# A change to a kernel

A Trainium2 kernel in Tile. Each change is traced through the code before it is run; then its result is given, and at the end why.

## The inputs

From the reference program:

~~~python
D_MODEL = 1024
BATCH = 1
SEQ = 2048
DEPTH = 1
GLA_HEADS = 4
GLA_DK = 64
GLA_DV = 128
GLA_QK_WIDTH = GLA_HEADS * GLA_DK
GLA_WIDTH = GLA_HEADS * GLA_DV
GATE_RANK = 16
GATE_NORMALIZER = 16.0
CHUNK = 64
CONV_WIDTH = D_MODEL // 2
CONV_GROUPS = 8
CONV_K = 3
MIX_WIDTH = GLA_WIDTH + CONV_WIDTH
D_FF = int(math.ceil(8 * D_MODEL / 3 / 256) * 256)
NORM_EPS = 1e-6
COL_Q = GLA_QK_WIDTH
COL_K = GLA_QK_WIDTH
COL_V = GLA_WIDTH
COL_G = GLA_WIDTH
COL_A = GATE_RANK
COL_CB = CONV_WIDTH
COL_CC = CONV_WIDTH
COL_CH = CONV_WIDTH
IN_COLS = COL_Q + COL_K + COL_V + COL_G + COL_A + COL_CB + COL_CC + COL_CH
kernel_name = "hymba_gla_shortconv_block"
_drawn_inputs = setup_inputs
def setup_inputs(seed: int = 0) -> dict:
    key = jax.random.key(seed)
    ks = jax.random.split(key, 16)
    f32 = jnp.float32
    n = lambda k, shape, scale: (jax.random.normal(k, shape, f32) * scale)
    return {
        "x": n(ks[0], (BATCH, SEQ, D_MODEL), 1.0),
        "norm1_g": 1.0 + n(ks[1], (DEPTH, D_MODEL), 0.02),
        "w_in": n(ks[2], (DEPTH, D_MODEL, IN_COLS), D_MODEL ** -0.5),
        "w_gate_up": n(ks[3], (DEPTH, GATE_RANK, GLA_QK_WIDTH), GATE_RANK ** -0.5),
        "b_gate": n(ks[4], (DEPTH, GLA_QK_WIDTH), 0.01),
        "gla_norm_g": 1.0 + n(ks[5], (DEPTH, GLA_DV), 0.02),
        "conv_w": n(ks[6], (DEPTH, CONV_K, CONV_WIDTH), CONV_K ** -0.5),
        "w_out": n(ks[7], (DEPTH, MIX_WIDTH, D_MODEL), MIX_WIDTH ** -0.5),
        "norm2_g": 1.0 + n(ks[8], (DEPTH, D_MODEL), 0.02),
        "w_ffn_gate": n(ks[9], (DEPTH, D_MODEL, D_FF), D_MODEL ** -0.5),
        "w_ffn_up": n(ks[10], (DEPTH, D_MODEL, D_FF), D_MODEL ** -0.5),
        "w_ffn_down": n(ks[11], (DEPTH, D_FF, D_MODEL), D_FF ** -0.5),
        "norm_f_g": 1.0 + n(ks[12], (D_MODEL,), 0.02),
    }
def setup_inputs(seed=0):
    import zlib
    import numpy as np
    out = dict(_drawn_inputs(seed))
    spreads = {}
    factors = {'b_gate': 8.0, 'gla_norm_g': 6.834, 'norm2_g': 4.98, 'norm_f_g': 2.887}
    for name, (base, spread) in spreads.items():
        noise = np.random.default_rng([zlib.crc32(name.encode()), seed]).standard_normal(out[name].shape)
        drawn = base * np.exp(spread * noise) if base else spread * noise
        out[name] = __import__('jax').numpy.asarray(drawn.astype(out[name].dtype))
    for name, factor in factors.items():
        out[name] = (out[name] * factor).astype(out[name].dtype)
    return out
~~~

## The kernel

This version passes the check below. Parts that the changes do not touch are left out, as marked.

~~~python
# ... lines 1 to 5 stand in the diff
from concourse import mybir
from concourse._compat import with_exitstack
from concourse.masks import make_identity
F32 = mybir.dt.float32
F32R = mybir.dt.float32r
U32 = mybir.dt.uint32
I32 = mybir.dt.int32
AF = mybir.ActivationFunctionType
ALU = mybir.AluOpType
PSUM = bass.MemoryType.PSUM
DRAM = bass.MemoryType.DRAM
P = 128
D = 1024
SEQ = 2048
PB = 512
NB = SEQ // PB
KD = D // P
PT = PB // P
HEADS = 4
# ... lines 25 to 27 left out
LAST_GROUP = GROUPS[-1]
EARLY = 7
EPS = 1e-6
PRODUCTS = [
    ("A11", "B11"), ("S1", "T1"), ("S2", "T2"), ("A12", "B21"),
    ("S3", "T3"), ("S4", "B22"), ("A22", "T4"),
# ... lines 34 to 36 left out
C_G1, C_G2, C_GF, C_BG, C_GN, C_CW = 0, 8, 16, 24, 26, 27
N_SMALL = 39
@with_exitstack
def tile_hymba_block(ctx, tc, x, xt, win, wa, wgu, wout, wffn, wdown, wdown_first, small, out):
    nc = tc.nc
    act, dve, pool, pe = nc.scalar, nc.vector, nc.gpsimd, nc.tensor
    def pool_of(name, bufs, **kw):
        return ctx.enter_context(tc.tile_pool(name=name, bufs=bufs, **kw))
    const = pool_of("const", 1)
    opp = pool_of("opp", 28)
    rawp = pool_of("rawp", 2)
    wqp = pool_of("wqp", 4)
    tp = pool_of("tp", 9)
    tiny = pool_of("tiny", 2)
# ... lines 51 to 53 left out
    mixer = mixing.enter_context(tc.tile_pool(name="mixer", bufs=1))
    mtiny = mixing.enter_context(tc.tile_pool(name="mtiny", bufs=2))
    bx = [mixing.enter_context(tc.tile_pool(name="bx", bufs=11)), None]
    ident = const.tile([P, P], F32, name="ident")
    make_identity(nc, ident)
    ones = const.tile([P, P], F32, name="ones")
# ... lines 60 to 76 left out
    carry = mixer.tile([P, HEADS, P], F32, name="carry")
# ... lines 78 to 86 left out
    s_kq, s_d, s_v, s_g = scratch("sk", 4), scratch("sd", 2), scratch("sv", 4), scratch("sg", 4)
# ... lines 88 to 90 left out
    s_act = [
        [
            {
                n: made_ahead(f"sa{half}_{m}_{n}", n)
                for n in ("B11", "B12", "B21", "B22", "T1", "T2", "T3", "T4")
# ... lines 96 to 98 left out
        for half in range(2)
    ]
    s_h2 = {n: [dram.tile([P, PB], F32, name=f"sf{n}_{k}") for k in range(4)] for n in LATER}
    s_h2p = {
        n: [made_ahead(f"sh{n}_{k}", n) for k in range(4)] for _, n in PRODUCTS
    }
    s_h1 = {
        n: [made_ahead(f"si{n}_{k}", n) for k in range(4)] for _, n in PRODUCTS
    }
    def col(c):
        return sml[:, c : c + 1]
    def bank(name="mm"):
        return ps.tile([P, PB], F32, name=name, tag="mm")
    def tt(name):
        return tp.tile([P, PB], F32, name=name, tag="t")
    def bt(name, shape=(P, PB)):
        return bx[0].tile(list(shape), F32, name=name, tag="b")
    def load(dst, src):
        return nc.sync.dma_start(dst, src)
    def store(dst, src):
# ... lines 119 to 132 stand in the diff
    def rsqrt(y, v, l, y0):
        act.activation(l, v, AF.Ln)
        e = act.activation(y0, l, AF.Exp, scale=-0.5)
        newton(y, v, l, y0)
        return e
    def newton(y, v, l, y0):
        dve.tensor_tensor(l, y0, y0, ALU.mult)
        dve.scalar_tensor_tensor(l, l, -0.5, v, ALU.mult, ALU.mult)
        dve.scalar_tensor_tensor(y, l, 1.5, y0, ALU.add, ALU.mult)
    def column_rstd(ssq, n, rb=None):
        rb = ssq if rb is None else rb
        tot = bank("tot")
        pe.matmul(tot[:], ones[:], ssq[:], start=True, stop=True)
        finish_rstd(rb, tot, n)
        return rb
    def position_rstd(n, *sums, into=()):
        s, rb = bank("rs"), bank("rb_ps")
        tot, v, l = [s[:, i * PT : (i + 1) * PT] for i in range(3)]
        y = tiny.tile([P, PT], F32, name="py", tag="py")[:]
        for t in range(PT):
            for i, ssq in enumerate(sums):
# ... lines 154 to 157 left out
        dve.tensor_scalar(v, tot, 1.0 / n, EPS, ALU.mult, ALU.add)
        rsqrt_by_exponent(v, l, y)
        rep = bt("rep", (P, PT, P))
# ... lines 161 to 163 left out
        for dst in (rb, *into):
# ... lines 165 to 167 left out
    def rsqrt_by_exponent(v, l, y):
        li = l.bitcast(I32)
        dve.tensor_scalar(li, v.bitcast(I32), 1, None, ALU.arith_shift_right)
        dve.tensor_scalar(y.bitcast(I32), li, -1, 0x5F3759DF, ALU.mult, ALU.add)
        for _ in range(3):
            dve.tensor_tensor(l, v, y, ALU.mult)
            dve.scalar_tensor_tensor(l, l, -0.5, y, ALU.mult, ALU.mult)
            dve.scalar_tensor_tensor(y, l, 1.5, y, ALU.add, ALU.mult)
    last_rep = []
    def finish_rstd(v, tot, n, rb=None):
        l, y0 = bt("l"), bt("y0")
# ... lines 179 to 191 left out
    def tick():
        pace[0] += 1
        if pace[0] % 2 == 0 or hurry:
            step()
        elif ahead and pace[0] % 4 == 1:
            next(ahead[0], None)
    def in_turn(one, *others):
        for other in others:
            for _ in other:
                yield
                if next(one, True) is None:
                    yield
        yield from one
# ... lines 205 to 207 left out
    def pause(n):
        for _ in range(n):
            yield
# ... lines 211 to 217 left out
    def no_operands():
        return {b: [] for _, b in PRODUCTS}
    def combine(src, g, rb, put):
        order = [kj for k in range(4) for kj in ((k, 0), (k, 1), (k + 4, 1), (k + 4, 0))]
        ahead = deque()
        def fetch():
            if order:
                k, j = order.pop(0)
                h = bt("h")
                load(h[:], src(k, j))
                ahead.append((k, j, h))
        def quad():
            k, j, h = ahead.popleft()
            fetch()
            return scaled(col(g + k), rb[j], h)
        fetch()
        fetch()
        for k in range(4):
            b11 = quad()
            put("B11", k, b11)
            yield
            b12, t1 = quad(), bt("t1")
            pool.tensor_tensor(t1[:], b12[:], b11[:], ALU.subtract)
            put("T1", k, t1)
            yield
            b22 = quad()
            pool.tensor_tensor(t1[:], b22[:], t1[:], ALU.subtract)
            put("T2", k, t1)
            yield
            pool.tensor_tensor(b12[:], b22[:], b12[:], ALU.subtract)
            put("T3", k, b12)
            yield
            b21 = quad()
            put("B21", k, b21)
            yield
            pool.tensor_tensor(t1[:], b21[:], t1[:], ALU.subtract)
            put("T4", k, t1)
# ... lines 255 to 331 stand in the diff
        if halves:
            h = halves.pop()
        else:
            h = wqp.tile([P, 2, PB], F32R, name="wq", tag="wq")
            if n == PB // 2:
# ... lines 337 to 342 stand in the diff
        raw = rawp.tile([P, 4 * PB], F32, name="raw", tag="raw")[:, 0 : 4 * n]
# ... lines 344 to 351 stand in the diff
        w = {"A11": weight_quarter(a11)}
        pool.tensor_tensor(s1, a21, a22, ALU.add)
# ... lines 354 to 365 stand in the diff
        n = len(op)
        c = slice(k * P, (k + 1) * P)
        wh, wl = w[:, 0, c], w[:, 1, c]
        xh, xl = op[k][:, 0, :], op[k][:, 1, :]
# ... lines 370 to 377 stand in the diff
                split(y[:], o[:, 0, :], o[:, 1, :])
        unsplit.clear()
        def mul(i, o=None):
            first = o is None
            o = bank() if first else o
            n, m = PRODUCTS[i]
            for k in range(len(ops[m])):
                product_step(o, w[n], ops[m], k, first)
            tick()
            return o
        def plus(t, o):
            dve.tensor_tensor(t[:], o[:], t[:], ALU.add)
            return t
        def copied(name, o, at):
            if onto is not None:
                return plus(onto[at], o)
            t = tt(name) if into is None else into[at]
            last_out[:] = [act.activation(t[:], o[:], AF.Copy)]
            return t
        oa = mul(0)
        c11 = copied("c11", oa, (0, 0))
        ob = mul(1)
        c22 = copied("c22", ob, (1, 1))
        mul(2, oa)
        c12 = copied("c12", oa, (0, 1))
        plus(c11, mul(3))
        mul(4, oa)
        plus(c22, oa)
        mul(5, ob)
        plus(c12, ob)
        mul(6, oa)
        if into is not None or onto is not None:
            copied("c21", oa, (1, 0))
        return [(0, 0, c11, False), (1, 1, c22, False), (0, 1, c12, False), (1, 0, oa, True)]
    def settled(c, in_psum):
        if not in_psum:
            return c
        s = tt("c11")
        act.activation(s[:], c[:], AF.Copy)
        return s
    last_silu = []
    def silu(c, in_psum):
        s = tt("sg") if in_psum else c
        last_silu[:] = [act.activation(s[:], c[:], AF.Silu)]
        return s
    def row_stats(b):
        ssq = mtiny.tile([P, PT, 2], F32, name="ssq", tag="ssq")
        def fetch(t):
            xs = [bt("xn") for _ in range(2)]
            for e, xn in enumerate(xs):
                r0 = b * PB + t * P
                load(xn[:], x[r0 : r0 + P, e * PB : (e + 1) * PB])
            return xs
        nxt = fetch(0)
        yield
        for t in range(PT):
            xs = nxt
            if t + 1 < PT:
                nxt = fetch(t + 1)
            with behind(last_out or unit_splits):
                for e, xn in enumerate(xs):
                    act.activation(xn[:], xn[:], AF.Square, accum_out=ssq[:, t, e : e + 1])
# ... lines 440 to 513 stand in the diff
        load(raw[:], wa)
# ... lines 515 to 533 stand in the diff
                store(s_h1[n][k][:], h[:])
                return
            hi, lo = [bx[0].tile([P, PB], F32R, name=e, tag="b") for e in ("hi", "lo")]
            split(h[:], hi[:], lo[:])
# ... lines 538 to 544 stand in the diff
        ops = no_operands()
        for _, n in PRODUCTS:
            ops[n] = [(load_whole if n in WHOLE else load_pair)(p) for p in src[n]]
        return ops
    def load_whole(src):
        o = opp.tile([P, 2, PB], F32R, name="op", tag="op")
        load(o[:, 1, :].bitcast(F32), src[:])
        split(o[:, 1, :].bitcast(F32), o[:, 0, :], o[:, 1, :])
        return o
    def load_pair(src):
        o = opp.tile([P, 2, PB], F32R, name="op", tag="op")
        load(o[:].bitcast(F32), src[:])
        return o
    def second_factor():
        low = slice(64, 96)
        factor = carry.rearrange("p h c -> p (h c)")
        with tc.issue_after(last_hi[0].ins):
            act.activation(wgu_sb[:], factor[0:96, 0:256], AF.Copy)
        dve.tensor_tensor(
            wgu_sb[low, :], factor[low, 0:256], wgu_sb[low, :].bitcast(F32), ALU.subtract
        )
        dve.memset(carry[:], 0.0)
    def gate(half, ops):
        a = bank("a_ps")
        names = "B11", "T1", "B21", "B22"
        for n in names:
            for k in range(4):
                q = {"B11": 3 * k + 1, "T1": 3 * k, "B21": 2 * k + 13, "B22": 2 * k + 12}[n]
                w = wa_sb[:, 32 * q : 32 * q + P]
                for e in range(2):
                    pe.matmul(
                        a[:], w, ops[n][k][:, e, :], start=(n, k, e) == ("B11", 0, 0),
                        stop=n == "B22" and k == 3 and e == 1, skip_group_check=True,
                    )
        stacks = []
        if half == 0:
            second_factor()
        for j in range(2):
            stack = bx[0].tile([96, PB], F32R, name="a_sb", tag="b")
            r, low = [slice(32 * n, 32 * n + 32) for n in (j, 1 - j)]
            act.activation(stack[r, :], a[r, :], AF.Copy)
            act.activation(stack[64:96, :], a[r, :], AF.Copy)
            dve.tensor_tensor(stack[low, :], a[r, :], stack[r, :].bitcast(F32), ALU.subtract)
            stacks.append(stack)
        yield
        for j in range(2):
            small = decays[2 * half + j] = [
                mtiny.tile([P, 2, PT], F32, name=n, tag=n, bufs=4) for n in ("em", "dn", "el")
            ]
            for i in range(2):
                z = bank("z")
                pe.matmul(
                    z[:], wgu_sb[:, i * P : (i + 1) * P], stacks[j][:], start=True, stop=True
                )
                forget_gate(2 * half + j, i, z, *small)
                yield
    def forget_gate(b, i, z, em, dn, el):
        bg = col(C_BG + i)
        t1, t2 = bt("g1"), bt("g2")
        act.activation(t1[:], z[:], AF.Abs, bias=bg)
        dve.tensor_scalar(t2[:], z[:], bg, 0.0, ALU.add, ALU.min)
        act.activation(t1[:], t1[:], AF.Exp, scale=-1.0)
        act.activation(t1[:], t1[:], AF.Ln, bias=one_t)
        dve.tensor_tensor(t2[:], t2[:], t1[:], ALU.subtract)
        for t in range(PT):
            s = slice(t * P, (t + 1) * P)
            dve.tensor_tensor_scan(t1[:, s], ones[:], t2[:, s], 0.0, ALU.mult, ALU.add)
        bs = t1.rearrange("p (a b) -> p a b", b=P)
        dd = t2.rearrange("p (a b) -> p a b", b=P)
        act.activation(em[:, i, :], bs[:, :, 63], AF.Exp, scale=1.0 / 16.0)
        dve.tensor_tensor(dd, bs, bs[:, :, 63:64].to_broadcast([P, PT, P]), ALU.subtract)
# ... lines 616 to 637 stand in the diff
            for r, j, c, p in next(units):
                store(s_g[2 * half + j][i0 + r][:], silu(c, p)[:])
        background.append(gla_half(half))
        for i0 in (0, 2):
            cc = {(r, j): settled(c, p) for r, j, c, p in next(units)}
            ch = {(r, j): c for r, j, c, _ in next(units)}
            for r in range(2):
                i = i0 + r
                left = halo[:, i, :]
                for j in range(2):
                    s = tp.tile([P, PB + 2], F32, name="u", tag="t")
                    dve.tensor_tensor(s[:, 2:], ch[r, j][:], cc[r, j][:], ALU.mult)
                    act.activation(s[:, 0:2], left, AF.Copy)
                    left = s[:, PB : PB + 2]
                    y = cc[r, j]
                    act.activation(y[:], s[:, 0:PB], AF.Copy, scale=col(C_CW + i))
                    for n in (1, 2):
                        dve.scalar_tensor_tensor(
                            y[:], s[:, n : n + PB], col(C_CW + 4 * n + i), y[:], ALU.mult, ALU.add
                        )
                if half == 0:
                    act.activation(halo[:, i, :], left, AF.Copy)
            for r, j, c, _ in next(units):
                y = cc[r, j]
                dve.tensor_tensor(y[:], c[:], y[:], ALU.mult)
                hi = tp.tile([P, PB], F32R, name="hi", tag="t")
                split(y[:], hi[:], y[:].bitcast(F32R))
                dst = s_mix[2 * half + j][i0 + r]
                store(dst[:, 0, :], hi[:].bitcast(F32))
                store(dst[:, 1, :], y[:])
    def gla_half(half):
        chunks = [(b, t) for b in (2 * half, 2 * half + 1) for t in range(PT)]
        with tc.issue_after(last_silu[0].ins):
            tables = act.preload_act_table_set("natural_log_exp_and_others")
# ... lines 672 to 689 left out
    done = set()
# ... lines 691 to 693 left out
        for dst, src in ((kq, s_kq[b]), (e[:, 2:4, :], s_d[b]), (vt, s_v[b]), (g, s_g[b])):
# ... lines 695 to 726 left out
    def gla_outputs(b, t, kq, kt, v, g):
        first = b == 0 and t == 0
        _, dn, el = decays[b]
# ... lines 730 to 734 left out
        if b < NB - 1 or t < PT - 1:
# ... lines 736 to 742 left out
            for i in range(2):
                last = el[:, i, t : t + 1]
# ... lines 745 to 752 left out
        ssq, l, y0 = [mtiny.tile([P, HEADS], F32, name=n, tag=n) for n in ("hsq", "hl", "hy")]
# ... lines 754 to 771 left out
        raw = rawp.tile([P, 4, PB], F32, name="raw", tag="raw")
# ... lines 773 to 788 left out
    def out_proj(half, ops, ahead=None, rest=None):
        ssq = []
# ... lines 791 to 828 left out
        for _ in range(6):
            yield
        rb = []
# ... lines 832 to 850 left out
        for _ in range(4):
# ... lines 852 to 865 left out
        rb = []
# ... lines 867 to 877 left out
        ops, loads = no_operands(), raw_loads[-2]
        for _, n in PRODUCTS:
# ... lines 880 to 914 left out
    def ffn_down(half):
# ... lines 916 to 918 left out
        for u, m0 in enumerate(GROUPS):
# ... lines 920 to 935 left out
            for d0 in range(0, KD, 2):
                src = wdown[4 * u - 4 + d0 // 2] if u else wdown_first[d0 // 2]
# ... lines 938 to 957 left out
                onto = {(r, j): y[d0 + r, j] for r in range(2) for j in range(2)}
                unit(src, ops, onto=onto, raw=None if d0 else raw)
                for r, j in ((0, 0), (1, 1), (0, 1), (1, 0)):
                    yy = onto[r, j]
# ... lines 962 to 970 left out
    def finish_later(half):
        for j in range(2):
            ssq = tiny.tile([P, PB], F32, name="ssx0", tag="ssx0", bufs=1)
# ... lines 974 to 979 left out
            rb = position_rstd(D, ssq)
# ... lines 981 to 986 left out
    def last_unit(src, ops, b12, y, ssq):
        raw = raw_weights(src)
        w = [weight_quarter(raw[:, i, :]) for i in (0, 1, 3, 2)]
        columns = (ops["B11"], ops["B21"]), (b12, ops["B22"])
        def gain(d, j):
# ... lines 992 to 999 left out
        def factors(j):
            v, y0 = [tiny.tile([P, PT], F32, name="py", tag="py") for _ in range(2)]
# ... lines 1002 to 1004 left out
            rep = bt("rep", (P, PT, P))
# ... lines 1006 to 1008 left out
        def spread(j, rep):
            rb = bank("rb_ps")
            for t in range(PT):
                turned = pe.transpose(rb[:, t * P : (t + 1) * P], rep[:, t, :], ident[:])
            act.activation(ssq[j][:], rb[:], AF.Copy)
            return rb, turned
        def scale(j, d, rb):
            eng, by = (dve, rb) if rb is not None else (pool, ssq[j])
# ... lines 1017 to 1021 left out
        with tc.issue_after(gained.ins):
            tables = act.preload_act_table_set("natural_log_exp_and_others")
        q = {}
        for j in range(2):
            for r in range(2):
                o = bank()
                for i in range(2):
                    with ExitStack() as stack:
                        if j or r or i:
                            stack.enter_context(tc.issue_after(done.ins))
                        if j and r and i:
                            rb, done = spread(0, rep)
                            add_up(1, ssq[1], True)
                            stack.enter_context(tc.issue_after(done.ins))
                        for k in range(len(b12)):
                            done = product_step(o, w[2 * r + i], columns[j][i], k, i == 0)
                if j and r:
                    for d in (2, 5, 6):
                        scale(0, d, None)
                    for d in (0, 1, 3):
                        scale(0, d, rb)
                yy = y[KD - 2 + r, j]
                added = dve.tensor_tensor(yy, o[:], yy, ALU.add)
                q[j] = tt("q")
                with tc.issue_after(tables.ins):
                    act.activation(q[j][:], yy, AF.Square)
                gain(KD - 2 + r, j)
                if not r:
                    pool.tensor_tensor(ssq[j][:], ssq[j][:], q[j][:], ALU.add)
                if j and not r:
                    add_up(0, ssq[0], True)
                    add_up(0, q[0], False)
                    rep = factors(0)
        for d in (4, 7):
            with tc.issue_after(added.ins):
                scale(0, d, rb)
        add_up(1, q[1], False)
        rep = factors(1)
        rb1, _ = spread(1, rep)
# ... lines 1061 to 1079 stand in the diff
    in_proj(1, ops)
    drain_background(lambda: (1, PT - 1) in done)
    ssq = out_proj(0, build_mix(0))
    drain_background(lambda: (3, PT - 1) in done)
    h2 = no_operands()
    ssq = out_proj(1, build_mix(1), h2_first(ssq, h2), h2_rest(h2))
    ahead.append(h2_ahead(ssq))
    mixing.close()
    bx[:] = [
        ctx.enter_context(tc.tile_pool(name=n, bufs=bufs, reuse_waits="tile"))
        for n, bufs in (("fx", 11), ("fo", 3))
    ]
    for half in range(2):
        ffn_up(half, load_h2() if half else h2)
        ffn_down(half)
    drain_background()
    for _ in ahead[0]:
        pass
_INS = ["x", "xt", "win", "wa", "wgu", "wout", "wffn", "wdown", "wdown_first", "small"]
_OUTS = [((NB, P, KD, PB), "float32")]
def _layout(i):
    import numpy as np
# ... lines 1102 to 1108 left out
    def unit(m, c0, c1):
        t0, t1 = tiles(m, c0), tiles(m, c1)
        quads = [t0[:4], t0[4:], t1[4:], t1[:4]]
        return np.stack(quads).transpose(2, 0, 1, 3).reshape(P, 4, PB)
    win = [unit(w, s, s + P) for s in (k, q, v, v + 256, g, g + 256)]
# ... lines 1114 to 1117 left out
    wgu = np.zeros((4, 32, 256), w.dtype)
# ... lines 1119 to 1128 left out
    def down(m0, n):
        us = []
# ... lines 1131 to 1156 left out
def kernel(**inputs):
# ... lines 1158 to 1165 left out
    for name in _INS:
        a = given[name]
        arrays[f"in_{name}_dram"] = a
        args.append(
            nc.dram_tensor(
# ... lines 1171 to 1173 left out
    for i, (shape, dtype) in enumerate(_OUTS):
        dt = _mybir.dt.from_np(_np.dtype(dtype))
        args.append(nc.dram_tensor(f"out_{i}_dram", shape, dt, kind="ExternalOutput").ap())
# ... lines 1177 to 1181 left out
~~~

## The check

Each version is built for the chip and then run in the instruction-level simulator with its race detector on. The run must end, and the outputs must be finite and agree with the reference within bounds. A version can fail by a data race, a semaphore race, a deadlock, NaN or inf, wrong values, a read of memory that it has not written, or a refusal by the build. The simulator fills memory that was never written with NaN and refuses most reads of bytes that still belong to an earlier tile. Tile gives a tile its slot at its first write; tiles of one tag take their slots in the order in which the code first writes them, while other ready work may be reordered; a deadlock over slots is found when the kernel is built. The race detector takes semaphore waits and drains, with what follows from them, as order. Queue order serves between TensorE's matmuls and transposes, except in the row-tile case below; on another engine it does not order a compute instruction's write after an earlier compute instruction's read, whatever the distance. It also counts as data races, when nothing orders them, two engines on one PSUM bank and 32-partition quadrant, reads included; two matmuls from different row tiles of one tiling mode into one bank and quadrant; and two Pool instructions in which different Q7 cores both read or both write the same 16 partitions, the cores being counted from each operand's start partition. A wait on an engine's compute instruction covers its earlier compute instructions. Most reads of SBUF or PSUM bytes last written under another tensor's name are refused, padding included.

## Change 1, to the kernel above

~~~diff
--- before.py
+++ after.py
@@ -1,5 +1,6 @@
 from contextlib import ExitStack, contextmanager
 from collections import deque
+from functools import partial
 from itertools import chain
 import concourse.bass as bass
 import concourse.tile as tile
@@ -119,14 +120,35 @@
         return nc.sync.dma_start(dst, src)
     last_hi, last_lo, raw_loads = [], [], []
     last_out = []
-    second_weights, unit_splits, unsplit = [], [], []
+    unit_splits, unsplit = [], []
     @contextmanager
     def behind(marks):
         with ExitStack() as stack:
             for m in marks:
                 stack.enter_context(tc.issue_after(m.ins))
             yield
+    tails, late, ordered = {}, [], []
+    def queued(eng, issue):
+        with behind([tails[eng]] if eng in tails else []):
+            tails[eng] = issue()
+        return tails[eng]
+    def catch_up():
+        while late:
+            last_lo[:] = [queued(dve, late.pop(0))]
+    def split_in_order(src, hi, lo, gain=None):
+        scale = 1.0 if gain is None else gain
+        last_hi[:] = [queued(act, lambda: act.activation(hi, src, AF.Copy, scale=scale))]
+        catch_up()
+        top = hi.bitcast(F32)
+        if gain is None:
+            late.append(lambda: dve.tensor_tensor(lo, src, top, ALU.subtract))
+        else:
+            late.append(
+                lambda: dve.scalar_tensor_tensor(lo, src, gain, top, ALU.mult, ALU.subtract)
+            )
     def split(src, hi, lo):
+        if ordered:
+            return split_in_order(src, hi, lo)
         last_hi[:] = [act.activation(hi, src, AF.Copy)]
         last_lo[:] = [dve.tensor_tensor(lo, src, hi.bitcast(F32), ALU.subtract)]
         return last_lo[0]
@@ -255,77 +277,6 @@
             yield
             put("B22", k, b22)
             yield
-    def build_first(quad, w):
-        ops = {b: [] for _, b in PRODUCTS}
-        h, o = {}, {}
-        quarters = ("A11", "A12"), ("A21", "A22")
-        los = []
-        def weight(n, i, *marks):
-            with ExitStack() as stack:
-                for m in (last_exp[0], *marks):
-                    stack.enter_context(tc.issue_after(m.ins))
-                w[n] = weight_quarter(first_raw[0][:, i, :])
-        weight("A11", 0, last_copy[0])
-        los.append(last_lo[0])
-        for j in range(2):
-            for r in range(2):
-                o[r, j] = bank()
-            for k in range(KD):
-                with tc.issue_after(los[-2 if len(los) > 2 else -1].ins):
-                    h[k, j] = quad(k, j)
-                if (j, k) == (0, 0):
-                    weight("A21", 3, last_scaled[0])
-                x = opp.tile([P, 2, PB], F32R, name="op", tag="op")
-                los.append(split(h[k, j][:], x[:, 0, :], x[:, 1, :]))
-                hi = last_hi[0]
-                if j == 0 and k in (1, 2):
-                    weight(*(("A12", 1), ("A22", 2))[k - 1], los[-1])
-                if j == 0 and k < PT:
-                    with tc.issue_after(hi.ins):
-                        row_squares(k)
-                if (j, k) == (0, PT + 2):
-                    rbs[1] = rows_rstd(squares[1][:, :, 0])
-                name = ("B11", "B12")[j] if k < 4 else ("B21", "B22")[j]
-                ops.setdefault(name, []).append(x)
-                c = slice(k % 4 * P, (k % 4 + 1) * P)
-                for r in range(2):
-                    q = w[quarters[r][k // 4]]
-                    with tc.issue_after(last_turn[0].ins):
-                        pe.matmul(o[r, j][:], q[:, 0, c], x[:, 0, :], start=k == 0, stop=False)
-                    pe.matmul(o[r, j][:], q[:, 1, c], x[:, 0, :], start=False, stop=False)
-                    pe.matmul(o[r, j][:], q[:, 0, c], x[:, 1, :], start=False, stop=k == KD - 1)
-        def differences(wanted):
-            for n, y, a, b in (
-                ("T1", (0, 0), (0, 1), (0, 0)), ("T2", (0, 0), (4, 1), (0, 0)),
-                ("T3", (0, 1), (4, 1), (0, 1)), ("T4", (0, 0), (4, 0), (0, 0)),
-            ):
-                for k in range(4 if n in wanted else 0):
-                    yy, aa, bb = [h[k + dk, j] for dk, j in (y, a, b)]
-                    with tc.issue_after(los[-1].ins):
-                        dve.tensor_tensor(yy[:], aa[:], bb[:], ALU.subtract)
-                    o = opp.tile([P, 2, PB], F32R, name="op", tag="op")
-                    ops[n].append(o)
-                    if n == "T4":
-                        unsplit.append((yy, o))
-                    else:
-                        with behind(second_weights):
-                            split(yy[:], o[:, 0, :], o[:, 1, :])
-        return ops, [(r, j, o[r, j], True) for j in range(2) for r in range(2)], differences
-    def plain_unit(src, ops, differences):
-        raw = raw_weights(src)
-        us, columns = [], (("B11", "B21"), ("B12", "B22"))
-        w = [weight_quarter(raw[:, i, :]) for i in (0, 1, 3, 2)]
-        second_weights[:] = last_hi + last_lo
-        differences(("T1", "T2", "T3"))
-        for r in range(2):
-            for j in range(2):
-                o = bank()
-                for i, n in enumerate(columns[j]):
-                    for k in range(4):
-                        product_step(o, w[2 * r + i], ops[n], k, i == 0)
-                    tick()
-                us.append((r, j, settled(o, True), False))
-        return us
     halves = []
     def weight_quarter(src):
         n = src.shape[-1]
@@ -337,6 +288,7 @@
                 halves.append(h[:, :, n:])
             h = h[:, :, 0:n]
         split(src, h[:, 0, :], h[:, 1, :])
+        catch_up()
         return h
     def raw_weights(src):
         n = src.shape[-1]
@@ -344,8 +296,12 @@
         raw = raw.rearrange("p (a n) -> p a n", a=4)
         raw_loads.append(load(raw, src))
         return raw
-    def unit_weights(src, raw=None):
+    def unit_weights(src, raw=None, between=()):
         raw = raw_weights(src) if raw is None else raw
+        between = iter(between)
+        def others():
+            for job in next(between, ()):
+                job()
         n = src.shape[-1]
         a11, a12, a22, a21 = [raw[:, i, :] for i in range(4)]
         s1 = rawp.tile([P, PB], F32, name="s1", tag="s1", bufs=1)[:, 0:n]
@@ -354,12 +310,18 @@
         pool.tensor_tensor(a21, a11, a21, ALU.subtract)
         pool.tensor_tensor(a11, s1, a11, ALU.subtract)
         w["S1"] = weight_quarter(s1)
+        others()
         w["S2"] = weight_quarter(a11)
+        others()
         w["A12"] = weight_quarter(a12)
+        others()
         w["S3"] = weight_quarter(a21)
+        others()
         pool.tensor_tensor(a12, a12, a11, ALU.subtract)
         w["S4"] = weight_quarter(a12)
+        others()
         w["A22"] = weight_quarter(a22)
+        others()
         halves.clear()
         return w
     def product_step(o, w, op, k, first):
@@ -370,8 +332,11 @@
         pe.matmul(o[:], wh, xh, start=first and k == 0, stop=False, skip_group_check=True)
         pe.matmul(o[:], wh, xl, start=False, stop=False, skip_group_check=True)
         return pe.matmul(o[:], wl, xh, start=False, stop=k == n - 1, skip_group_check=True)
-    def unit(src, ops, into=None, onto=None, raw=None):
-        w = unit_weights(src, raw)
+    def unit(src, ops, into=None, onto=None, raw=None, between=()):
+        w = unit_weights(src, raw, between)
+        if ordered:
+            catch_up()
+            ordered.clear()
         unit_splits[:] = last_hi + last_lo
         with behind(unit_splits):
             for y, o in unsplit:
@@ -440,74 +405,251 @@
             yield
         dve.tensor_tensor(ssq[:, :, 0], ssq[:, :, 0], ssq[:, :, 1], ALU.add)
         squares[b] = ssq
-    def rows_rstd(ssq, tables=True):
-        v, l, y0 = [mtiny.tile([P, PT], F32, name=n, tag=n) for n in ("msq", "rl", "ry")]
+    def rows_rstd(ssq):
+        v, l, y = [mtiny.tile([P, PT], F32, name=n, tag=n) for n in ("msq", "rl", "ry")]
         dve.tensor_scalar(v[:], ssq, 1.0 / D, EPS, ALU.mult, ALU.add)
-        if tables:
-            last_exp[:] = [rsqrt(v[:], v[:], l[:], y0[:])]
-        else:
-            rsqrt_by_exponent(v[:], l[:], y0[:])
-            v = y0
+        rsqrt_by_exponent(v[:], l[:], y[:])
         rb_ps, rep = bank("rb_ps"), bt("rep", (P, PT, P))
         for t in range(PT):
-            last_copy[:] = [
-                dve.tensor_copy(rep[:, t, :], v[:, t : t + 1].to_broadcast([P, P]))
-            ]
-            last_turn[:] = [
-                pe.transpose(rb_ps[:, t * P : (t + 1) * P], rep[:, t, :], ident[:])
-            ]
+            dve.tensor_copy(rep[:, t, :], y[:, t : t + 1].to_broadcast([P, P]))
+            pe.transpose(rb_ps[:, t * P : (t + 1) * P], rep[:, t, :], ident[:])
         return rb_ps
-    rbs, raws, first_weights, last_load, rows, squares = {}, {}, {}, [], {}, {}
-    last_scaled, last_turn = [], []
-    first_raw, last_exp, last_copy = [], [], []
-    def row_squares(t):
-        act.activation(rows[t], rows[t], AF.Square, accum_out=squares[1][:, t, 0:1])
-    def first_loads():
-        raw = rawp.tile([P, 4, PB], F32, name="raw", tag="raw")
-        first_raw[:] = [raw]
-        xrs = {}
-        for b in range(2):
-            squares[b] = mtiny.tile([P, PT, 2], F32, name="ssq", tag="ssq")
+    rbs, squares = {}, {}
+    def opening():
+        w_raw = rawp.tile([P, 4, PB], F32, name="raw", tag="raw")
+        h, raw_op, rows, w = {}, {}, {}, {}
+        for j in range(2):
+            for k in range(KD):
+                if j:
+                    h[k, j] = bt("h")
+                elif k < 4:
+                    h[k, j] = tiny.tile(
+                        [P, PB], F32, name="h", tag=("ssx0", "ssx1", "rb", "rb")[k],
+                        bufs=1 if k < 2 else 2,
+                    )
+                else:
+                    h[k, j] = tt("h")
+        def fetch_x(k, j):
+            load(h[k, j][:], xt[j, :, k, :])
+        def fetch_w(i):
+            load(w_raw[:, i, :], win[0][:, i, :])
+        def fetch_rows(b, t):
+            rows[b, t] = opp.tile([P, 2 * PB], F32, name="xr", tag="op")
+            r0 = b * PB + t * P
+            load(rows[b, t][:], x[r0 : r0 + P, :])
+        warm = bank("warm")
+        for _ in range(12):
+            pe.matmul(warm[:, 0:P], ones[:], ones[:], start=True, stop=True)
+        fetch_w(0)
+        fetch_x(0, 0)
+        fetch_w(3)
+        for k in (1, 2, 3):
+            fetch_x(k, 0)
+        fetch_w(1)
+        fetch_x(4, 0)
+        fetch_w(2)
+        fetch_x(5, 0)
+        for t in (0, 1):
+            fetch_rows(0, t)
+        for k in (6, 7):
+            fetch_x(k, 0)
+        for t in (2, 3):
+            fetch_rows(0, t)
+        for k in range(KD):
+            fetch_x(k, 1)
+        raw = raw_weights(win[1])
+        for t in range(PT):
+            fetch_rows(1, t)
+        raw2 = raw_weights(win[2])
+        for i in range(6):
+            load(
+                carry[16 * i : 16 * i + 16, 0:2, :],
+                wgu[0:16, :].rearrange("p (h c) -> p h c", c=P),
+            )
+        ordered.append(True)
+        def weight(n, src):
+            w[n] = wqp.tile([P, 2, PB], F32R, name="wq", tag="wq")
+            split(src, w[n][:, 0, :], w[n][:, 1, :])
+        def operand(k, j):
+            x = raw_op[k, j] = opp.tile([P, 2, PB], F32R, name="op", tag="op")
+            split_in_order(h[k, j][:], x[:, 0, :], x[:, 1, :], col(C_G1 + k))
+        def square(b, t):
+            if b not in squares:
+                squares[b] = mtiny.tile([P, PT, 2], F32, name="ssq", tag="ssq")
+            r = rows[b, t][:]
+            queued(
+                act,
+                lambda: act.activation(
+                    r, r, AF.Square, accum_out=squares[b][:, t, 0:1]
+                ),
+            )
+        def first_estimate(b):
+            v, l, y = [mtiny.tile([P, PT], F32, name=n, tag=n) for n in ("msq", "rl", "ry")]
+            ssq = squares[b][:, :, 0]
+            queued(
+                dve, lambda: dve.tensor_scalar(v[:], ssq, 1.0 / D, EPS, ALU.mult, ALU.add)
+            )
+            queued(act, lambda: act.activation(l[:], v[:], AF.Ln))
+            queued(act, lambda: act.activation(y[:], l[:], AF.Exp, scale=-0.5))
+            return v, l, y
+        def spread(v, l, y):
+            for f in (
+                lambda: dve.tensor_tensor(l[:], y[:], y[:], ALU.mult),
+                lambda: dve.scalar_tensor_tensor(l[:], l[:], -0.5, v[:], ALU.mult, ALU.mult),
+                lambda: dve.scalar_tensor_tensor(v[:], l[:], 1.5, y[:], ALU.add, ALU.mult),
+            ):
+                queued(dve, f)
+            rep = bt("rep", (P, PT, P))
             for t in range(PT):
-                xrs[b, t] = opp.tile([P, 2 * PB], F32, name="xr", tag="op")
-                rows[t] = xrs[b, t][:]
-        for c in range(2):
-            for t in range(PT):
-                f = slice(c * PB, (c + 1) * PB)
-                load(xrs[0, t][:, f], x[t * P : (t + 1) * P, f])
-        for i in (0, 3, 1, 2):
-            raw_loads.append(load(raw[:, i, :], win[0][:, i, :]))
-        for t in range(PT):
-            load(xrs[1, t][:], x[PB + t * P : PB + (t + 1) * P, :])
+                queued(
+                    dve,
+                    lambda: dve.tensor_copy(
+                        rep[:, t, :], v[:, t : t + 1].to_broadcast([P, P])
+                    ),
+                )
+            return rep
+        def turn(rep, mark):
+            rb = bank("rb_ps")
+            with behind([mark]):
+                for t in range(PT):
+                    done = pe.transpose(rb[:, t * P : (t + 1) * P], rep[:, t, :], ident[:])
+            return rb, done
+        def keep(b, rb):
+            rbs[b] = bt("rb")
+            queued(act, lambda: act.activation(rbs[b][:], rb[:], AF.Copy))
+        def normed(k, j):
+            y = h[k, j][:]
+            queued(
+                dve,
+                lambda: dve.scalar_tensor_tensor(
+                    y, y, col(C_G1 + k), rbs[j][:], ALU.mult, ALU.mult
+                ),
+            )
+        def out(o, dst, j):
+            c = tt("c")
+            queued(dve, lambda: dve.tensor_tensor(c[:], o[:], rbs[j][:], ALU.mult))
+            store(dst[:], c[:])
+        def difference(y, a, b):
+            queued(dve, lambda: dve.tensor_tensor(y[:], a[:], b[:], ALU.subtract))
+        ops = no_operands()
+        def final(n, k, y):
+            o = opp.tile([P, 2, PB], F32R, name="op", tag="op")
+            ops[n].append(o)
+            split(y[:], o[:, 0, :], o[:, 1, :])
+        def made(n):
+            for k in range(4):
+                b11, b12, b21, b22 = h[k, 0], h[k, 1], h[k + 4, 0], h[k + 4, 1]
+                y, a, b = {
+                    "B11": (b11, None, None), "B21": (b21, None, None), "B22": (b22, None, None),
+                    "T1": (b11, b12, b11), "T2": (b11, b22, b11), "T3": (b12, b22, b12),
+                    "T4": (b11, b21, b11),
+                }[n]
+                if a is not None:
+                    difference(y, a, b)
+                final(n, k, y)
+        o = {(u, r, j): None for u in range(2) for j in range(2) for r in range(2)}
+        def step3(acc, q, k, x, first, last):
+            c = slice(k % 4 * P, (k % 4 + 1) * P)
+            pe.matmul(acc[:], q[:, 0, c], x[:, 0, :], start=first, stop=False)
+            pe.matmul(acc[:], q[:, 1, c], x[:, 0, :], start=False, stop=False)
+            return pe.matmul(acc[:], q[:, 0, c], x[:, 1, :], start=False, stop=last)
+        def column(k, j):
+            for r in range(2):
+                if k == 0:
+                    o[0, r, j] = bank()
+                q = w[(("A11", "A12"), ("A21", "A22"))[r][k // 4]]
+                last = step3(o[0, r, j], q, k, raw_op[k, j], k == 0, k == KD - 1)
+            return last
+        weight("A11", w_raw[:, 0, :])
+        operand(0, 0)
+        weight("A21", w_raw[:, 3, :])
+        for k in (1, 2, 3):
+            operand(k, 0)
+        weight("A12", w_raw[:, 1, :])
+        operand(4, 0)
+        weight("A22", w_raw[:, 2, :])
+        operand(5, 0)
+        square(0, 0)
+        square(0, 1)
+        operand(6, 0)
+        operand(7, 0)
+        square(0, 2)
+        square(0, 3)
+        catch_up()
         for k in range(KD):
-            raws[1, k] = bt("h")
-            last_load[:] = [load(raws[1, k][:], xt[1, :, k, :])]
-        q2 = opp.tile([P, 2, PB], F32, name="q", tag="op")
-        for c in range(2):
-            for k in range(4 * c, 4 * c + 4):
-                raws[0, k] = bank("xt")
-            for t in range(PT):
-                xr = xrs[0, t][:, c * PB : (c + 1) * PB]
-                act.activation(
-                    q2[:, t % 2, :], xr, AF.Square, accum_out=squares[0][:, t, c : c + 1]
-                )
-                for k in range(4):
-                    pe.transpose(
-                        raws[0, 4 * c + k][:, t * P : (t + 1) * P], xr[:, k * P : (k + 1) * P],
-                        ident[:],
-                    )
+            column(k, 0)
+        operand(0, 1)
+        est = first_estimate(0)
+        operand(1, 1)
+        operand(2, 1)
+        rep = spread(*est)
+        catch_up()
+        for k in range(3):
+            mark = column(k, 1)
+        rb, turned = turn(rep, mark)
+        operand(3, 1)
+        keep(0, rb)
+        operand(4, 1)
+        operand(5, 1)
+        normed(0, 0)
+        operand(6, 1)
+        normed(1, 0)
+        operand(7, 1)
+        catch_up()
+        with behind([turned]):
+            for k in range(3, KD):
+                column(k, 1)
+        normed(2, 0)
+        out(o[0, 0, 0], s_kq[0][0], 0)
+        normed(3, 0)
+        out(o[0, 1, 0], s_kq[0][1], 0)
+        for n, i in (("A11", 0), ("A21", 3)):
+            weight(n, raw[:, i, :])
+        made("B11")
+        square(1, 0)
+        square(1, 1)
+        for n, i in (("A12", 1), ("A22", 2)):
+            weight(n, raw[:, i, :])
+        square(1, 2)
+        square(1, 3)
+        for k in range(4, KD):
+            normed(k, 0)
+        est = first_estimate(1)
+        catch_up()
+        rep = spread(*est)
+        def second(j, i):
+            for r in range(2):
+                if i == 0:
+                    o[1, r, j] = bank()
+                q = w[(("A11", "A12"), ("A21", "A22"))[r][i]]
+                for k in range(4 * i, 4 * i + 4):
+                    last = step3(o[1, r, j], q, k, raw_op[k, j], k == 0, k == KD - 1)
+            return last
+        rb, turned = turn(rep, second(0, 0))
+        keep(1, rb)
+        with behind([turned]):
+            for j, i in ((0, 1), (1, 0), (1, 1)):
+                second(j, i)
         for k in range(4):
-            h = tt("h")
-            dve.tensor_copy(h[:], raws[0, k][:])
-            raws[0, k] = h
-        ssq = squares[0]
-        dve.tensor_tensor(ssq[:, :, 0], ssq[:, :, 0], ssq[:, :, 1], ALU.add)
-        rbs[0] = rows_rstd(ssq[:, :, 0])
-        rbs["copy"] = bt("rb")
-        act.activation(rbs["copy"][:], rbs[0][:], AF.Copy)
+            normed(k, 1)
+        for r in range(2):
+            out(o[0, r, 1], s_kq[1][r], 1)
+        for k in range(4, KD):
+            normed(k, 1)
+        made("T1")
+        between = [
+            [partial(made, "T2")],
+            [partial(out, o[1, r, 0], s_kq[0][2 + r], 0) for r in range(2)],
+            [partial(made, "B21")],
+            [partial(out, o[1, r, 1], s_kq[1][2 + r], 1) for r in range(2)]
+            + [partial(made, "T3")],
+            [partial(made, "B22")],
+            [partial(made, "T4")],
+        ]
+        return ops, raw2, between
     def scaled(g, rb, h, into=None):
         y = h if into is None else into
-        last_scaled[:] = [dve.scalar_tensor_tensor(y[:], h[:], g, rb[:], ALU.mult, ALU.mult)]
+        dve.scalar_tensor_tensor(y[:], h[:], g, rb[:], ALU.mult, ALU.mult)
         return y
     def gate_weights():
         raw = bt("wa", (P, KD, 32))
@@ -515,19 +657,11 @@
         top = wa_sb[:, 0 : 12 * 32].rearrange("p (k e c) -> p k e c", e=6, c=16)
         low = wa_sb[:, 12 * 32 : 20 * 32].rearrange("p (k e c) -> p k e c", e=4, c=16)
         r0, r1 = raw[:, 0:4, 0:16], raw[:, 4:8, 0:16]
-        with behind(second_weights):
+        with behind(unit_splits):
             split(r0, top[:, :, 2, :], top[:, :, 3, :])
             split(r0, top[:, :, 4, :], top[:, :, 5, :])
             split(r1, low[:, :, 2, :], low[:, :, 3, :])
         yield
-    def build_h():
-        def quad(k, j):
-            in_psum = j == 0 and k >= 4
-            return scaled(
-                col(C_G1 + k), rbs["copy" if in_psum else j], raws[j, k],
-                tt("h") if in_psum else None,
-            )
-        return build_first(quad, first_weights)
     def h1_ahead():
         def put(n, k, h):
             if n in WHOLE:
@@ -538,7 +672,7 @@
             for e, y in enumerate((hi, lo)):
                 store(s_h1[n][k][:, e, :], y[:].bitcast(F32))
         for b in (2, 3):
-            rbs[b] = rows_rstd(squares[b][:, :, 0], tables=False)
+            rbs[b] = rows_rstd(squares[b][:, :, 0])
             yield
         yield from combine(lambda k, j: xt[2 + j, :, k, :], C_G1, (rbs[2], rbs[3]), put)
     def load_pairs(src):
@@ -616,22 +750,16 @@
         act.activation(el[:, i, :], dd[:, :, P - 1], AF.Exp, scale=1.0 / 16.0)
         dve.tensor_tensor(dn[:, i, :], em[:, i, :], el[:, i, :], ALU.mult)
         store(s_d[b][i][:], t2[:])
-    def in_proj(half, ops, first=None, differences=None):
+    def in_proj(half, ops, raw=None, between=()):
         def units():
-            for u in range(12):
-                with ExitStack() as stack:
-                    if half == 0 and u == 1:
-                        stack.enter_context(tc.issue_after(last_load[0].ins))
-                    if half or u > 1:
-                        us = unit(win[u], ops)
-                    else:
-                        us = plain_unit(win[u], ops, differences) if u else first
-                if half == 0 and u == 1:
-                    del ops["B12"]
-                    differences(("T4",))
-                yield us
+            if half == 0:
+                yield unit(win[2], ops, raw=raw, between=between)
+            for u in range(0 if half else 3, 12):
+                yield unit(win[u], ops)
         units = units()
         for dst, i0 in ((s_kq, 0), (s_kq, 2), (s_v, 0), (s_v, 2)):
+            if half == 0 and dst is s_kq:
+                continue
             for r, j, c, p in next(units):
                 store(dst[2 * half + j][i0 + r][:], settled(c, p)[:])
         for i0 in (0, 2):
@@ -1061,19 +1189,16 @@
         for d in range(KD):
             scale(1, d, None if d in (2, 5) else rb1)
     act.preload_act_table_set("natural_log_exp_and_others")
-    first_loads()
-    for i in range(6):
-        load(carry[16 * i : 16 * i + 16, 0:2, :], wgu[0:16, :].rearrange("p (h c) -> p h c", c=P))
-    ops, first, differences = build_h()
+    ops, raw, between = opening()
     hurry.append(True)
     background.extend(
         [
-            gate_weights(), pause(8), in_turn(gate(0, ops), row_stats(2), row_stats(3)),
+            pause(1), gate_weights(), pause(5), in_turn(gate(0, ops), row_stats(2), row_stats(3)),
             unhurried(),
             h1_ahead(),
         ]
     )
-    in_proj(0, ops, first, differences)
+    in_proj(0, ops, raw, between)
     drain_background(lambda: len(background) < 2)
     ops = load_pairs(s_h1)
     background.append(gate(1, ops))
~~~

### Trace

1. The hunks in order.
- `partial` is imported.
- `queued`, `late`, `catch_up` and `split_in_order` are added. While `ordered` is set, each lo subtraction is deferred.
- `build_first` and `plain_unit` go.
- `weight_quarter` calls `catch_up`. `unit_weights` runs `between` jobs, and `unit` clears `ordered`.
- `opening` replaces `first_loads`. It touches tags b (11 slots), t (9), op (28), wq (4), raw (2), mm, ssx0, ssx1, rb, ssq and the queue order of SP, ACT, DVE and PE.
- `gate_weights` waits behind `unit_splits`. `in_proj` skips the kq units for half 0, and the pauses change.

2. Operand legality.
- `act.activation(hi, src, AF.Copy, scale=scale)` with a pointer scale has the form of `scale=col(C_CW + i)`; only the F32R output is new.
- `out` reads `o` from PSUM and `rbs[j]` from SBUF, because `keep` copies it into `bt("rb")`. The Trainium skill, PSUM — Partial Sum Buffer, allows VectorE one PSUM tensor input, and that limit is met.
- `warm` is 128 columns with start and stop, reading the constant `ones`.

3. Are deferred lo halves written before PE reads them?
- `catch_up()` precedes `column(k, 0)`, `column(0..2, 1)` and `column(3..7, 1)`.
- The second set of weights is flushed by later splits and by the `catch_up()` before `spread`, ahead of `second`.
- Is `h` overwritten before its lo is taken? `normed(0, 0)` comes long after. `normed(k, 1)` follows the flush of `operand(7, 1)`.
- In `made("T1")`, `difference` overwrites b11, whose B11 lo was flushed by `weight("A12")`. The last T1 lo is flushed by `weight_quarter(a11)`, before `pool` overwrites a11 and before T2.
- T3 for k=3 is flushed in the S4 quarter, T4 in `unit`.

4. Values.
- Unit 0 and unit 1 use x·g without rstd, and `out` multiplies by the per-column `rbs[j]`. The scale commutes with the projection.
- T1 = b12−b11, T2 = b22−T1, T3 = b22−b12 and T4 = b21−T2 match `combine`.
- `s_kq[j][r]` and `s_kq[j][2 + r]` match the old destinations.
- `Square` with `accum_out` covers 1024 columns, the whole row, and the divisor is D.

5. Tag b, 11 slots. Eight `h[k, 1]`, `rep`, `rbs[0]` make 10. The first `rep` frees after `turn`; then come the second `rep` and `rbs[1]`, for a peak of 11. Its writers wait only on earlier transposes. The fit is exact.

6. Tag t, 9 slots. `h[4..7, 0]` take four, and each `c` is freed by its store. Unit 2 needs c11, c22, c12 and one settled tile. h[4..7, 0] free at T4. The printed lines fit. The bufs for ssx1 and rb elsewhere are left out.

7. Tag op, 28 slots, in write order.
- Loads: rows(0,0..3) and rows(1,0..3), 8 tiles, all first in code order.
- `raw_op` j=0 brings 16. rows(0,·) free at `square`. `raw_op` j=1 gives 20 live. `made("B11")` gives 24. `square(1,·)` frees 4, leaving 20.
- T1 gives 24 and T2 gives 28.
- B21 needs a release. `raw_op[k, 0]` are last read by `second(0, 1)`, and `raw_op[k, 1]` by `second(1, 1)`. These matmuls need the second weights, banks and the second `turn`, all ahead of B21 in code order, so they do not wait on B21. The final count is B11, T1, T2, B21, T3, B22, T4 = 28, which fits.

8. Tag wq, 4 slots.
- The first four weights are read up to `column(7, 1)`. `weight("A11", raw...)` on ACT waits for `column(3, 1)`; A12 and A22 wait for `column(7, 1)`. Those matmuls need `operand(7, 1)`, which is earlier in both chains.
- Unit 2's A11 waits for `second(1, 0)`, S1 likewise; S2 and A12 wait for `second(1, 1)`.
- S3 is the fifth quarter of unit 2. It needs the slot of A11, freed by `mul(0)`, which reads A11 and B11 only.
- S4 needs S1's slot, freed by `mul(1)` on T1, made earlier. A22 needs S2's slot, freed by `mul(2, oa)` on T2, made earlier.
- Does `mul(0)` wait on anything behind S3? Only on its bank, examined next.

9. Tag mm. The definition of `ps` is left out. The Trainium skill, PSUM — Partial Sum Buffer, gives 8 banks, and the removed code held eight `bank("xt")` tiles.
- Order of first writes: warm, o000, o010, o001, o011, rb, o100, o110, rb, o101, o111, oa, ob.
- warm has no reader and frees at once. At the first rb, five are live, and `keep(0)` frees it.
- `out(o[0,0,0])` and `out(o[0,1,0])` free two. o001, o011, o100, o110 and the second rb make five. o101 and o111 bring six while rb is freed.
- `out(o[0, r, 1])` sits before T1 on the DVE chain. oa and ob therefore find banks with only o100, o110, o101 and o111 live, six in all.
- No cycle: `mul(0)` proceeds, and S3 gets its slot.

10. Tag raw, 2 slots.
- `w_raw` and `raw` fill them. The load of `raw2` waits until the four splits of `w_raw` finish; these depend only on earlier loads.
- The `carry` loads and the `store` calls on SP come after it. No split of `w_raw` needs them.
- rows(1,·) take free op slots.

11. PSUM collisions. `rb` is written by PE, then read by ACT alone. Each `o` is read by DVE alone, after its last matmul. Each is a separate tile and so a separate bank, and Tile tracks the dependencies. Each accumulation group owns its bank, with `start` at k == 0.

12. Background timing.
- `tick` is first called in unit 2's `mul`, after `ordered.clear()` and after all `between` jobs. `gate` then finds B11, T1, B21 and B22 complete, and `unit_splits` is set.
- `gate_weights` asks for its b slot in code order after T3 and B22, the last readers of `h[k, 1]`.
- `ssq` has two slots. squares[0] and squares[1] are released after `first_estimate`; only their column 0 is read, and it is written.
- The body of `step` is left out.

13. Forced order. The `queued` chains follow code order on ACT and DVE. PE is tied only by `behind([mark])` and `behind([turned])`. The first `turn` needs `rep`, which needs `square(0, 3)` and `first_estimate(0)`; none of these waits on `column(3.., 1)`. The second `turn` needs `spread`, which sits behind A22's lo, which needs `column(7, 1)`, earlier on PE. All edges point forward in code order except the wq waits settled in step 8 and the raw slot wait of step 10.

14. Weighing. No fault appears in the printed lines. The riskiest new access is the fifth quarter S3 in the ordered chain, which waits on `mul(0)`. It is closed by `made("B11")` and `made("T1")` preceding `unit`, and by the free banks of step 9. The exact fits in b (11) and op (28) carry the remaining risk, a deadlock at build. The forecast is a pass.

Verdict before the run: it passes the check (chance of passing: 77 in 100).

### Result

The version passed the check. It also gave the right result on a Trainium2 chip.

## Why change 1 passed

A near version read memory that it had not written, or went out of bounds:

~~~text
RuntimeError: Attempt to read data for sbuf tensor op_579 (id: 57) accessed memory that's uninitialized
~~~

From that version to this one:

~~~diff
--- before.py
+++ after.py
@@ -289,4 +289,5 @@
             h = h[:, :, 0:n]
         split(src, h[:, 0, :], h[:, 1, :])
+        catch_up()
         return h
     def raw_weights(src):
@@ -575,4 +576,5 @@
         square(0, 2)
         square(0, 3)
+        catch_up()
         for k in range(KD):
             column(k, 0)
@@ -582,4 +584,5 @@
         operand(2, 1)
         rep = spread(*est)
+        catch_up()
         for k in range(3):
             mark = column(k, 1)
@@ -593,4 +596,5 @@
         normed(1, 0)
         operand(7, 1)
+        catch_up()
         with behind([turned]):
             for k in range(3, KD):
~~~

The change most easily breaks at the deferred lo half. While `ordered` is set, `split_in_order` issues the hi copy at once but only appends the subtraction into `lo` to `late`. It is traced at the next split or the next `catch_up()`. Tile draws its dependencies from the order in which accesses are traced, so a matmul traced before that subtraction reads `x[:, 1, :]` with no writer to wait on. The deferral comes from the code.

The `catch_up()` lines before each group of `column` calls keep it right. Without the one after `square(0, 3)`, the lo of `operand(7, 0)` is still in `late` when `column(7, 0)` issues `pe.matmul(acc[:], q[:, 0, c], x[:, 1, :], start=False, stop=last)`, because `square` goes through `queued` and flushes nothing. The same holds for `operand(2, 1)` before `column(2, 1)` and for `operand(7, 1)` before `column(7, 1)`.

The near version lacked these three lines and a fourth, the `catch_up()` in `weight_quarter`, which traces the lo of a weight quarter before `pool` overwrites its source. Its message names an uninitialized read of an `op` tile, `op_579`. That tile is likely `raw_op[7, 0]`, the first unflushed operand in code order; the message does not name the reader. On a chip that matmul would read the lo half with nothing to hold it until the subtraction has written it; not run.

The trace in hindsight. Step 3 decided it: it named the `catch_up()` before each group of `column` calls, the lines whose absence gave the near version's message. Its clause "T3 for k=3 is flushed in the S4 quarter" holds: T3 is made in the `others()` after S3, and the next split is that of S4. Steps 5 and 14 call the fit in tag b exact, which is false: `keep(1, rb)` writes `rbs[1]` only after the transposes that last read the second `rep`, so 10 of the 11 slots suffice in `opening`. In step 7 the final count of 28 in tag op recomputes, but "T1 gives 24 and T2 gives 28" and "B21 needs a release" overcount: `raw_op[0..3, 0]` are last read by `second(0, 0)`, which precedes the second `turn` on which T1 depends, so four slots are free by then. The successful build settles the deadlock doubt over these tags and over S3's slot. Steps 6, 9 and 12 rested on left-out lines: the pool of `ps`, the bufs of ssx1 and rb, the body of `step`.

To carry over. When a change defers an instruction into a list that a later call flushes, check for each reader of its output that the flush is traced before that reader. The last item queued before a group of readers is the one left behind.
